# A change to a kernel

A Trainium2 kernel in raw Bass. Each change is traced through the code before it is run; then its result is given, and at the end why.

## The inputs

From the reference program:

~~~python
D_MODEL = 2048
BATCH = 1
SEQ = 512
DEPTH = 1
DEC_BATCH = 8
DEC_SEQ = 1
PAST_LEN = 4096
PAGE_SIZE = 128
GROUP_WIDTH = D_MODEL // 4
SSD_WIDTH = GROUP_WIDTH
SSD_HEAD_DIM = 64
SSD_HEADS = SSD_WIDTH // SSD_HEAD_DIM
SSD_GROUPS = 2
SSD_STATE = 64
SSD_CONV = 4
SSD_CHUNK = 128
XBC_WIDTH = SSD_WIDTH + 2 * SSD_GROUPS * SSD_STATE
S5_WIDTH = GROUP_WIDTH
S5_CH = 16
S5_GROUPS = S5_WIDTH // S5_CH
S5_STATE = 64
SC_WIDTH = GROUP_WIDTH
SC_CONV = 3
POOL_WIDTH = GROUP_WIDTH
POOL_WINDOWS = (2, 4, 8, 16)
POOL_GROUP = POOL_WIDTH // len(POOL_WINDOWS)
POOL_HIST = max(POOL_WINDOWS) - 1
N_MEM = 256
XA_HEADS = 4
XA_HEAD_DIM = D_MODEL // XA_HEADS
D_FF = 4 * D_MODEL
EPS = 1e-6
IN_SPLIT_SIZES = (SSD_WIDTH, XBC_WIDTH, SSD_HEADS, S5_WIDTH, SC_WIDTH, SC_WIDTH, SC_WIDTH, POOL_WIDTH)
IN_WIDTH = sum(IN_SPLIT_SIZES)
kernel_name = 'hymba_ssd_s5_conv_pool_step'
~~~

The reference program's inputs, by name, type and shape:

~~~text
x_prompt: float32 [1, 512, 2048]
x_sample: float32 [8, 1, 2048]
mem_prompt: float32 [1, 256, 2048]
state_ssd_conv: float32 [1, 8, 3, 768]
state_ssd: float32 [1, 8, 8, 64, 64]
state_s5_re: float32 [1, 8, 32, 64]
state_s5_im: float32 [1, 8, 32, 64]
state_sconv: float32 [1, 8, 2, 512]
state_pool: float32 [1, 8, 15, 512]
cache_mem_k: float32 [1, 8, 256, 4, 512]
cache_mem_v: float32 [1, 8, 256, 4, 512]
norm_mix_g: float32 [1, 2048]
w_in: float32 [1, 2048, 3848]
ssd_conv_w: float32 [1, 4, 768]
ssd_conv_b: float32 [1, 768]
ssd_dt_bias: float32 [1, 8]
ssd_a_log: float32 [1, 8]
ssd_d: float32 [1, 8]
s5_lam_re: float32 [1, 32, 64]
s5_lam_im: float32 [1, 32, 64]
s5_log_dt: float32 [1, 32]
s5_b_re: float32 [1, 32, 64, 16]
s5_b_im: float32 [1, 32, 64, 16]
s5_c_re: float32 [1, 32, 16, 64]
s5_c_im: float32 [1, 32, 16, 64]
s5_d: float32 [1, 512]
s5_w_glu: float32 [1, 512, 512]
s5_b_glu: float32 [1, 512]
sc_conv_w: float32 [1, 3, 512]
pool_w: float32 [1, 4, 128, 128]
pool_scale: float32 [1, 512]
mix_out_g: float32 [1, 2048]
w_out: float32 [1, 2048, 2048]
norm_xa_g: float32 [1, 2048]
norm_mem_g: float32 [1, 2048]
w_q: float32 [1, 2048, 2048]
w_k: float32 [1, 2048, 2048]
w_v: float32 [1, 2048, 2048]
w_o: float32 [1, 2048, 2048]
norm_mlp_g: float32 [1, 2048]
w_up: float32 [1, 2048, 8192]
w_down: float32 [1, 8192, 2048]
final_norm_g: float32 [2048]
~~~

## The kernel

This version passes the check below. Parts that the changes do not touch are left out, as marked.

~~~python
from contextlib import ExitStack
import numpy as np
import concourse.bass as bass
from concourse import mybir
from concourse.alu_op_type import AluOpType as ALU
F32 = mybir.dt.float32
F32R = mybir.dt.float32r
ACT = mybir.ActivationFunctionType
AX = mybir.AxisListType
P = 128
D = 2048
KT = D // P
SEQ = 512
NS = 8
TOK = SEQ + NS
HALF = TOK // 2
# ... lines 17 to 19 left out
DFF = 4 * D
# ... lines 21 to 24 left out
NC = SEQ // CH
NST = 16
XAH = 4
# ... lines 28 to 30 left out
PH = 15
# ... lines 32 to 39 stand in the diff
PI2_C = float(2 * np.pi - PI2_A - PI2_B)
# ... lines 41 to 43 left out
FIRST = (0, 2, 1, 3)
# ... lines 45 to 63 left out
    return c
# ... lines 65 to 82 stand in the diff
    pass
def build(nc, io, consts_ap, outs):
    xscr = nc.dram_tensor("xscr", [P, KT, TOK], F32, kind="Internal").ap()
    uscr = nc.dram_tensor("uscr", [IN_W, TOK], F32, kind="Internal").ap()
# ... lines 87 to 91 left out
    R_H = base
    R_A = R_H + KT * TOK * 4
    R_B = R_A + 2 * KT * TOK * 4
    R_W = R_B + 2 * KT * TOK * 4
    R_S = R_W + 10 * 4096
    here = {"at": R_S}
    def at(name, shape, off, dt=F32):
        return nc.alloc_sbuf_tensor_at(name, shape, dt, offset=off)
# ... lines 100 to 108 left out
    with ctx:
        def sem(name):
            return ctx.enter_context(nc.semaphore(name))
# ... lines 112 to 114 left out
        LO = KT * TOK * 4
# ... lines 116 to 121 left out
        q = at("q", [P, KT, TOK], R_A)
        oh = at("oh", [P, KT, TOK], R_B, F32R)
# ... lines 124 to 131 stand in the diff
        xnat = at("xnat", [P, 5, D], R_B)
        mnat = at("mnat", [P, 2, D], R_B + 40960)
# ... lines 134 to 144 left out
        sm = at("sm", [P, 24, NST], R_B + 12288)
# ... lines 146 to 152 left out
        BU = R_B + 32768
# ... lines 154 to 162 left out
        tb = at("tb", [P, NC, P], R_A + 33152)
# ... lines 164 to 178 left out
        pu = at("pu", [P, 2, PH + TOK + 1], BU + 8320)
# ... lines 180 to 188 left out
        zt = at("zt", [P, 2, TOK], BU + 21440)
# ... lines 190 to 200 left out
        ones = small("ones", [P, P])
        causal = small("causal", [P, P])
        mks = small("mks", [P, 112])
# ... lines 204 to 206 left out
        scw = small("scw", [P, 4, 3])
# ... lines 208 to 216 stand in the diff
        dwl = small("dwl", [P, KT, NH], F32R)
# ... lines 218 to 229 left out
        hsq = at("hsq", [P, TOK], here["at"])
# ... lines 231 to 234 left out
        lin = ctx.enter_context(nc.psum_tensor("lin", [P, 4, 512], F32))
        aux = ctx.enter_context(nc.psum_tensor("aux", [P, 4, 512], F32))
        s = Signals()
        s.cst_in = sem("cst_in")
        s.gain_in = sem("gain_in")
        s.gmix_in = sem("gmix_in")
        s.par_in = sem("par_in")
        s.x_in0 = sem("x_in0")
# ... lines 243 to 249 stand in the diff
        s.xs_st = sem("xs_st")
        s.raw0 = sem("raw0")
        s.raw1 = sem("raw1")
        s.w_hi = sem("w_hi")
        s.w_lo = sem("w_lo")
        s.pe_unit = sem("pe_unit")
        s.tile_free = sem("tile_free")
# ... lines 257 to 260 left out
        s.sq_done = sem("sq_done")
        s.ss_done = sem("ss_done")
        s.stat_mm = sem("stat_mm")
        s.inv_done = sem("inv_done")
# ... lines 265 to 300 left out
        s.pl_ev = sem("pl_ev")
# ... lines 302 to 313 stand in the diff
        s.dt_ask = sem("dt_ask")
        s.dt_act = sem("dt_act")
# ... lines 316 to 323 stand in the diff
        s.sm_ev = sem("sm_ev")
# ... lines 325 to 378 left out
        s.spv = sem("spv")
# ... lines 380 to 388 stand in the diff
        s.pe_own = sem("pe_own")
        s.act_own = sem("act_own")
# ... lines 391 to 403 stand in the diff
        def flat(t):
            return t[:].rearrange("p k n -> p (k n)")
        def lin_tile(b):
            return lin[:, 2 * b:2 * b + 2, 0:HALF]
        def kp(w):
# ... lines 409 to 414 stand in the diff
        block = ctx.enter_context(nc.Block())
        @block.sync
        def _(sp):
            def load_tokens(c):
# ... lines 419 to 425 stand in the diff
                    sp.wait_ge(s.w_lo, pos - 1)
                slot = FIRST[pos]
                sp.dma_start(raw[:, pos % 2, :].rearrange("p (k n) -> p k n", n=P),
                             kp(io["w_in"])[:, 8 * (slot % 2):8 * (slot % 2) + 8,
                                            C_U5 + P * (slot // 2):C_U5 + P * (slot // 2) + P]).then_inc(raw_rdy[pos % 2], 16)
            def load(T, slot, src, shape):
                sp.wait_ge(s.w_hi, 4 * T + (slot - 1))
                sp.wait_ge(s.w_lo, 4 * T + (slot - 1))
                dst = raw[:, slot % 2, :].rearrange("p (k n) -> p k n", n=shape)
                sp.dma_start(dst, src).then_inc(raw_rdy[slot % 2], 16)
            def load_pair(T, w, col, k0=0, turned=0):
                load_slots(T, w, col, range(4), k0, turned)
            def load_slots(T, w, col, slots, k0=0, turned=0):
                for slot in slots:
                    load(T, slot, kp(w)[:, bass.ds(k0 + 8 * ((slot + turned) % 2), 8), bass.ds(col + P * (slot // 2), P)], P)
            def dma(out, in_, sm):
                sp.dma_start(out, in_).then_inc(sm, 16)
# ... lines 443 to 481 left out
            def load_piece(hd, i):
# ... lines 483 to 492 left out
                src = io["cache_k" if kv == 0 else "cache_v"][b].rearrange("(m p) n -> p m n", p=P)
# ... lines 494 to 497 left out
            for hd in range(XAH):
# ... lines 499 to 516 left out
                elif hd == XAH - 2:
                    load_pair(T_O, io["w_o"], 0)
                for i in range(12, 16):
# ... lines 520 to 530 stand in the diff
                dma(outs["y_prompt"].rearrange("(t p) n -> p t n", p=P)[:, :, w], ynat[:, 0:4, w], s.out_st)
                dma(outs["y_sample"][:, w], ynat[0:NS, 4, w], s.out_st)
            sp.wait_ge(s.out_st, 16 * N_OUT)
        @block.gpsimd
        def _(pool):
            step = Steps(pool, s.pool_own)
            def lo_unit(T, slot):
                pool.wait_ge(s.w_hi, 4 * T + slot + 1)
# ... lines 539 to 566 left out
            for k in range(KT):
                pool.wait_ge(s.sq_done, k + 1)
# ... lines 569 to 575 left out
            for n in range(8, 52):
# ... lines 577 to 584 stand in the diff
            def hi_units(first, last, T0=T_KV):
                for g in range(first, last):
                    slot, n = g % 4, 4 * T0 + g
                    act.wait_ge(raw_rdy[slot % 2], 16 * (n // 2 + 1))
                    act.wait_ge(s.pe_unit, n - 3)
                    act.activation(whi[:, slot, :], raw[:, slot % 2, :], ACT.Copy).then_inc(s.w_hi, 1)
            def hi_first(pos):
                act.wait_ge(raw_rdy[pos % 2], 16 * (pos // 2 + 1))
                act.activation(whi[:, FIRST[pos], :], raw[:, pos % 2, :], ACT.Copy).then_inc(s.w_hi, 1)
            def hi_turn(T):
                hi_slots(T, range(4))
            def hi_slots(T, slots):
                for slot in slots:
                    act.wait_ge(raw_rdy[slot % 2], 32 * T + 16 * (slot // 2 + 1))
                    act.wait_ge(s.pe_unit, 4 * T + (slot - 3))
                    act.activation(whi[:, slot, :], raw[:, slot % 2, :], ACT.Copy).then_inc(s.w_hi, 1)
            def dma(out, in_, sm):
                act.dma_start(out, in_).then_inc(sm, 16)
# ... lines 603 to 611 stand in the diff
                    act.wait_ge(s.ss_done, n)
                act.activation(sqt[:], src, ACT.Square).then_inc(s.sq_done, 1)
            mov = {0: xh}
            act.wait_ge(s.gmix_in, 16)
            for k in range(KT):
                for pos in ((0, 1), (2,), (3,))[k] if k < 3 else ():
                    hi_first(pos)
                if k == 12:
                    act.wait_ge(s.par_in, 16 * N_PAR)
                    act.activation(dwh[:], dwt[:], ACT.Copy).then_inc(s.dt_hi, 1)
# ... lines 622 to 624 left out
            dma(xscr, xT[:], s.xs_st)
# ... lines 626 to 632 stand in the diff
            act.wait_ge(s.x_tr, KT)
            for i, g in enumerate(("s5_b_re", "s5_b_im")):
# ... lines 635 to 638 left out
            act.wait_ge(s.ss_done, KT)
# ... lines 640 to 666 left out
            def store_u(T):
                for t in (2 * T, 2 * T + 1):
                    act.wait_ge(s.tile_free, t + 1)
                    src = stg[:, t % 2, :] if t >= 6 else (sqt[:], ssq[:])[t % 2]
# ... lines 671 to 687 left out
            def load_short(i):
                for j, c0 in enumerate((C_C, C_HV, C_B)):
# ... lines 690 to 698 stand in the diff
            load_short(1)
# ... lines 700 to 821 left out
            for hd in range(NH):
                act.wait_ge(s.g_pre, hd + 1)
                act.activation(gm[:, hd % 2, :], gm[:, hd % 2, :], ACT.Exp).then_inc(s.g_exp, 1)
                if hd % 2 == 0:
                    i = hd // 2
# ... lines 827 to 833 stand in the diff
# ... lines 834 to 838 left out
            def mix_hi(k):
                act.activation(mixh[:, k, :], y[:, k, :], ACT.Copy).then_inc(s.split_hi, 1)
# ... lines 841 to 876 left out
            def residual_pair(m, n, t, mo, g):
                for i in range(2):
                    act.wait_ge(s.tile_free, t + (i + 1))
                    act.wait_ge(s.ss_done, n + i)
                    src = flat(h)[:, bass.ds(TOK * (m + i), TOK)]
                    act.activation(flat(mo)[:, bass.ds(TOK * (m + i), TOK)], src, ACT.Copy,
                                   scale=gains[:, g, bass.ds(m + i, 1)]).then_inc(s.split_hi, 1)
                    act.activation(sqt[:], src, ACT.Square).then_inc(s.sq_done, 1)
# ... lines 885 to 899 left out
            for hd in range(XAH):
                last = hd == XAH - 1
# ... lines 902 to 927 left out
            with act.Fori(0, 8) as p:
# ... lines 929 to 963 stand in the diff
                step(act.activation(ynat[:, 0:4, P * k:P * k + P],
                                    aux[:, 2 * (k % 2), :].rearrange("p (t n) -> p t n", t=4), ACT.Copy), s.f_nat)
# ... lines 966 to 969 left out
        def _(pe):
            step = Steps(pe, s.pe_own)
            def out_unit(T, i, half, t, hi, lo, ready, order):
                if half == 0 and not (isinstance(t, int) and t < 2):
                    pe.wait_ge(s.tile_free, t - 1)
                slot = 2 * i + half
                pe.wait_ge(s.w_lo, 4 * T + slot + 1)
                for n in range(8 * half, 8 * half + 8):
# ... lines 978 to 980 left out
                    wh = whi[:, slot, P * (k % 8):P * (k % 8) + P]
                    wl = wlo[:, slot, P * (k % 8):P * (k % 8) + P]
# ... lines 983 to 986 left out
                mm.then_inc(s.pe_unit, 1)
# ... lines 988 to 990 left out
            def pair(T, t, hi, lo, ready=None, order=range(KT)):
                out_tile(T, 0, t, hi, lo, ready, order)
                out_tile(T, 1, t + 1, hi, lo, ready, order)
# ... lines 994 to 1008 stand in the diff
                    for i in range(4):
                        pe.transpose(aux[:, b, P * i:P * i + P], xnat[:, i, P * k:P * k + P], idn[:])
                    pe.transpose(aux[:, b + 1, 0:NS], xnat[0:NS, 4, P * k:P * k + P], idn[0:NS, 0:NS]).then_inc(s.x_tr, 1)
                kk = k - 2
                if kk == 0:
                    pe.wait_ge(s.w_lo, 2)
                if kk == 8:
                    pe.wait_ge(s.w_lo, 4)
                if kk >= 0:
                    pe.wait_ge(s.split_lo, kk + 1)
                    for i in range(2):
                        slot = 2 * i + kk // 8
                        wh = whi[:, slot, P * (kk % 8):P * (kk % 8) + P]
                        wl = wlo[:, slot, P * (kk % 8):P * (kk % 8) + P]
                        for part, (w, m) in enumerate(((wh, xh), (wh, xl), (wl, xh))):
                            for f in range(2):
                                mm = pe.matmul(lin[:, 2 * i + f, 0:HALF], w, m[:, kk, HALF * f:HALF * f + HALF],
                                               start=(kk == 0 and part == 0), stop=(kk == KT - 1 and part == 2))
                        if kk == 7 and i == 0:
# ... lines 1028 to 1034 stand in the diff
                for n, (w, m) in enumerate(((dwh, xh), (dwh, xl), (dwl, xh))):
# ... lines 1036 to 1228 left out
            mm.then_inc(s.tm_tr, 1)
# ... lines 1230 to 1236 stand in the diff
                    mm = pe.matmul(aux[:, 2 + g, P * c:P * c + P], xc[r:r + 64, 4, CH * c:CH * c + CH],
# ... lines 1238 to 1241 left out
            for j in range(4):
# ... lines 1243 to 1246 left out
                else:
# ... lines 1248 to 1255 stand in the diff
                if i >= 1:
# ... lines 1257 to 1339 left out
            with pe.Fori(1, 8) as p:
                pair(p + T_O, 2 * p + O_O, oh, ol)
# ... lines 1342 to 1356 stand in the diff
                if k >= 2:
# ... lines 1358 to 1364 left out
        def _(v):
            step = Steps(v, s.dve_own)
            def tt(out, a, b, op, sm=None):
                step(v.tensor_tensor(out, a, b, op), sm)
# ... lines 1369 to 1373 left out
            def stt(out, a, sc, b, op0, op1, sm=None):
                step(v.scalar_tensor_tensor(out=out, in0=a, scalar=sc, in1=b, op0=op0, op1=op1), sm)
            def cp(out, a, sm=None):
                step(v.tensor_copy(out, a), sm)
# ... lines 1378 to 1398 left out
            def evict_u(t):
# ... lines 1400 to 1407 left out
                    out = stg[:, t % 2, :]
# ... lines 1409 to 1416 stand in the diff
# ... lines 1417 to 1618 left out
            v.wait_ge(s.tm_tr, 1)
# ... lines 1620 to 1627 stand in the diff
                   causal[:].unsqueeze(1).to_broadcast([P, NC, CH]), ALU.mult, s.sm_ev)
            short_conv(2)
            short_conv(3)
            for j in range(4):
                v.wait_ge(s.ea_act, j + 1)
                cp(decs[:, j, :], gm[:, j % 2, CH - 1:SEQ:CH])
# ... lines 1634 to 1640 stand in the diff
                n = PH + SEQ
                src, dst = u, a
                for d in range(i + 1):
                    sh, lo = 1 << d, PH - (w - (2 << d))
                    tt(dst[:, lo:n], src[:, lo:n], src[:, lo - sh:n - sh], ALU.add)
                    src, dst = dst, (b if dst is a else a)
# ... lines 1647 to 1772 left out
            def residual_pair(T, m, n, lo, g):
                for i in range(2):
                    v.wait_ge(s.pe_unit, 4 * T + (2 * i + 2))
                    w = bass.ds(TOK * (m + i), TOK)
                    ht = flat(h)[:, w]
                    tt(halves(ht), lin_tile(i), halves(ht), ALU.add, s.tile_free)
                    if lo is not None:
                        v.wait_ge(s.split_hi, n + (i + 1))
                        stt(flat(lo[0])[:, w], ht, gains[:, g, bass.ds(m + i, 1)], flat(lo[1])[:, w].bitcast(F32),
                            ALU.mult, ALU.subtract, s.split_lo)
                    if n is not None:
                        v.wait_ge(s.sq_done, (4 * KT if lo is None else 0) + n + (i + 1))
                        tt(ssq[:], ssq[:], sqt[:], ALU.add, s.ss_done)
# ... lines 1786 to 1863 left out
# ... lines 1864 to 1899 stand in the diff
                stt(h[:, k, :], h[:, k, :], gains[:, 5, k:k + 1], rB[:], ALU.mult, ALU.mult, s.f_ev)
# ... lines 1901 to 1914 left out
_SHORT = {"mem_prompt": "mem", "cache_mem_k": "cache_k", "cache_mem_v": "cache_v"}
# ... lines 1916 to 1925 left out
def kernel(**inputs):
# ... lines 1927 to 1929 left out
    arrays, io = {}, {}
    for name, shape in _IN.items():
        a = np.ascontiguousarray(inputs[name]).reshape(shape)
        arrays["in_" + name] = a
        io[_SHORT.get(name, name)] = nc.dram_tensor("in_" + name, shape, mybir.dt.from_np(a.dtype), kind="ExternalInput").ap()
# ... lines 1935 to 1940 left out
~~~

## The check

Each version is built for the chip and then run in the instruction-level simulator with its race detector on. The run must end, and the outputs must be finite and agree with the reference within bounds. A version can fail by a data race, a semaphore race, a deadlock, NaN or inf, wrong values, a read of memory that it has not written, or a refusal by the build. The simulator fills memory that was never written with NaN and refuses most reads of bytes that still belong to an earlier tile.

## Change 1, to the kernel above

~~~diff
--- before.py
+++ after.py
@@ -32,8 +32,13 @@
 C_Z, C_XBC, C_DT, C_U5, C_B, C_C, C_HV, C_POOL = 0, 512, 1280, 1288, 1800, 2312, 2824, 3336
 IN_W = 3848
 T_KV, T_OUT, T_Q, T_O, T_MLP = 15, 31, 39, 47, 55
-N_CHUNK = DFF // D
-T_END = T_MLP + 16 * N_CHUNK
+C_FF = 1024
+N_CHUNK = DFF // C_FF
+N_UP, N_DN = 4, 8
+U_MLP, U_C = 4 * T_MLP, 4 * N_UP + 7 * N_DN
+L_C = 4 * N_UP + 5 * N_DN
+F_C = 2 * N_UP + 3 * N_DN
+R_C = 32 * N_UP + 16 * (N_DN // 2)
 O_KV, O_OUT, O_Q, O_O, O_MLP = 30, 38, 54, 70, 86
 PI2_A = 6.28125
 PI2_B = float((np.float32(2 * np.pi - PI2_A).view(np.uint32) & np.uint32(0xFFFFE000)).view(np.float32))
@@ -65,18 +70,22 @@
 class Steps:
     def __init__(self, eng, own):
         self.eng, self.own, self.n, self.loop_i, self.per = eng, own, {}, [], {}
-    def __call__(self, ins, sem=None):
+    def __call__(self, ins, sem=None, first=None):
         sem = sem or self.own
         ins.then_inc(sem, 1)
         self.n[sem] = self.n.get(sem, 0) + 1
         at = self.n[sem]
-        for i, per in self.loop_i:
+        for i, per, _ in self.loop_i:
             at = i * per.get(sem, 0) + at
+        if first:
+            self.eng.wait_ge(*first)
         self.eng.wait_ge(sem, at)
     def enter(self, i, per):
-        self.loop_i.append((i, {s: c for s, c in per}))
+        self.loop_i.append((i, {s: c for s, c in per}, dict(self.n)))
     def leave(self, turns):
-        _, per = self.loop_i.pop()
+        _, per, before = self.loop_i.pop()
+        for k, v in self.n.items():
+            assert v - before.get(k, 0) == per.get(k, 0), (k, v, before.get(k, 0), per.get(k, 0))
         for k, c in per.items():
             self.n[k] = self.n.get(k, 0) + c * (turns - 1)
 class Signals:
@@ -124,8 +133,11 @@
         ol = at("ol", [P, KT, TOK], R_B + LO, F32R)
         mh = at("mh", [P, KT, TOK], R_A, F32R)
         ml = at("ml", [P, KT, TOK], R_A + LO, F32R)
-        fh = at("fh", [P, KT, TOK], R_B, F32R)
-        fl = at("fl", [P, KT, TOK], R_B + LO, F32R)
+        fh = at("fh", [P, 7, 4, HALF], R_B, F32R)
+        fl = at("fl", [P, 7, 4, HALF], R_B + 7 * 4 * HALF * 4, F32R)
+        uu = at("uu", [P, 8, HALF], R_B + 2 * 7 * 4 * HALF * 4)
+        sqf = at("sqf", [P, 2, TOK], R_A)
+        ssf = at("ssf", [P, TOK], R_A + 2 * TOK * 4)
         raw = at("raw", [P, 2, 1024], R_W)
         whi = at("whi", [P, 4, 1024], R_W + 8192, F32R)
         wlo = at("wlo", [P, 4, 1024], R_W + 8192 + 16384, F32R)
@@ -208,9 +220,15 @@
         c4 = small("c4", [P, 4, 4])
         dtb = small("dtb", [NH, 4])
         rB = small("rB", [P, TOK])
+        W2 = here["at"]
+        rawb = at("rawb", [P, 2, 1024], W2)
+        s1 = at("s1", [P, 4, P], W2 + 8192)
+        s2 = at("s2", [P, 4, P], W2 + 10240)
+        ck = at("ck", [P, 3, HALF], W2 + 12288)
+        c_p1, c_p5, c_u2, c_u3 = ck[:, 0, :], ck[:, 1, :], ck[:, 2, :], uu[:, 7, :]
+        assert W2 + 12288 + 3 * HALF * 4 <= 229344
         ssq = small("ssq", [P, TOK])
         sqt = small("sqt", [P, TOK])
-        upr = at("upr", [P, TOK], here["at"])
         dtr = small("dtr", [NH, TOK])
         dwt = small("dwt", [P, KT, NH])
         dwh = small("dwh", [P, KT, NH], F32R)
@@ -243,7 +261,6 @@
         s.x_in1 = sem("x_in1")
         s.x_in2 = sem("x_in2")
         s.x_in3 = sem("x_in3")
-        s.x_in4 = sem("x_in4")
         s.mem_in = sem("mem_in")
         s.st_in = sem("st_in")
         s.s5_in = sem("s5_in")
@@ -302,12 +319,9 @@
         s.cv_in0 = sem("cv_in0")
         s.sc_in0 = sem("sc_in0")
         s.sc_in1 = sem("sc_in1")
-        s.pu0 = sem("pu0")
-        s.pu1 = sem("pu1")
-        s.z_in0 = sem("z_in0")
-        s.z_in1 = sem("z_in1")
+        s.pz_in0 = sem("pz_in0")
+        s.pz_in1 = sem("pz_in1")
         s.sel_in = sem("sel_in")
-        s.cst2_in = sem("cst2_in")
         s.cv_in1 = sem("cv_in1")
         s.cv_acc = sem("cv_acc")
         s.cv_act = sem("cv_act")
@@ -316,8 +330,6 @@
         s.dt_done = sem("dt_done")
         s.tm_tr = sem("tm_tr")
         s.tm_ev = sem("tm_ev")
-        s.tb_tr = sem("tb_tr")
-        s.tb_ev = sem("tb_ev")
         s.xt_tr = sem("xt_tr")
         s.xt_ev = sem("xt_ev")
         s.sc_mm = sem("sc_mm")
@@ -380,9 +392,14 @@
         s.po_ev = sem("po_ev")
         s.so_tr = sem("so_tr")
         s.so_ev = sem("so_ev")
-        s.up_sq = sem("up_sq")
         s.hid_hi = sem("hid_hi")
         s.hid_lo = sem("hid_lo")
+        s.rawb0 = sem("rawb0")
+        s.rawb1 = sem("rawb1")
+        s.w_sum = sem("w_sum")
+        s.w_lod = sem("w_lod")
+        s.c_cp = sem("c_cp")
+        s.up_u = sem("up_u")
         s.f_ev = sem("f_ev")
         s.f_tr = sem("f_tr")
         s.f_nat = sem("f_nat")
@@ -391,13 +408,13 @@
         s.dve_own = sem("dve_own")
         s.pool_own = sem("pool_own")
         raw_rdy = (s.raw0, s.raw1)
-        x_in = (s.x_in0, s.x_in1, s.x_in2, s.x_in3, s.x_in4)
+        rawb_rdy = (s.rawb0, s.rawb1)
+        x_in = (s.x_in0, s.x_in1, s.x_in2, s.x_in3)
         pj = (s.pj0, s.pj1)
         kv_out = (s.kv0, s.kv1)
         cv_in = (s.cv_in0, s.cv_in1)
         sc_in = (s.sc_in0, s.sc_in1)
-        pu_in = (s.pu0, s.pu1)
-        z_in = (s.z_in0, s.z_in1)
+        pz_in = (s.pz_in0, s.pz_in1)
         pc_in = (s.pc0, s.pc1, s.pc2, s.pc3)
         def halves(t):
             return t.rearrange("p (a b) -> p a b", a=2)
@@ -409,6 +426,26 @@
             return w.rearrange("(k p) n -> p k n", p=P)
         def copied(k):
             return k + 1 + (k + 1) // 4
+        def blocks(buf):
+            k1, k2 = (buf[:, k, :].rearrange("p (k n) -> p k n", k=4) for k in range(2))
+            return k1[:, :, 0:P], k2[:, :, 0:P], k1[:, :, P:2 * P], k2[:, :, P:2 * P]
+        def sources(buf):
+            a11, a12, a21, a22 = blocks(buf)
+            return a11, s1[:], s2[:], a11, a21, a12, a22
+        def slot7(t, i):
+            return t[:, i // 2, 512 * (i % 2):512 * (i % 2) + 512]
+        def quad(t):
+            return t.rearrange("p (k n) -> p k n", k=4)
+        raws = (raw, rawb)
+        def banks(par):
+            return ((lin[:, 0, 0:HALF], lin[:, 1, 0:HALF], lin[:, 2, 0:HALF]) if par == 0 else
+                    (lin[:, 3, 0:HALF], aux[:, 0, 0:HALF], aux[:, 1, 0:HALF]))
+        def hcol(m, f):
+            return flat(h)[:, bass.ds(TOK * m + HALF * f, HALF)]
+        def up_n(c, p, slot):
+            return U_C * c + 4 * p + (U_MLP + slot + 1)
+        def dn_n(c, q, i):
+            return U_C * c + 7 * q + (U_MLP + 4 * N_UP + i + 1)
         def in_row(t):
             return C_U5 + P * t if t < 20 else P * (t - 20)
         ctx.enter_context(nc.allow_non_contiguous_dma(reason="small parameters and states"))
@@ -419,7 +456,7 @@
                 sp.dma_start(xnat[:, 0:4, 512 * c:512 * c + 512],
                              io["x_prompt"].rearrange("(t p) n -> p t n", p=P)[:, :, 512 * c:512 * c + 512]).then_inc(x_in[c], 16)
             load_tokens(0)
-            sp.dma_start(xnat[0:NS, 4, :], io["x_sample"]).then_inc(x_in[4], 16)
+            sp.dma_start(xnat[0:NS, 4, :], io["x_sample"]).then_inc(x_in[0], 16)
             def load_first(pos):
                 if pos >= 2:
                     sp.wait_ge(s.w_hi, pos - 1)
@@ -520,11 +557,51 @@
                     load_piece(hd, i)
             with sp.Fori(1, 8) as p:
                 load_pair(p + T_O, io["w_o"], 256 * p)
-            with sp.Fori(0, N_CHUNK) as c:
-                with sp.Fori(0, 8) as p:
-                    load_pair(16 * c + p + T_MLP, io["w_up"], 2048 * c + 256 * p)
-                with sp.Fori(0, 8) as p:
-                    load_pair(16 * c + p + (T_MLP + 8), io["w_down"], 256 * p, 16 * c)
+            def load_up(c, p):
+                for slot in range(4):
+                    if isinstance(p, int) and slot < 2:
+                        if slot == 0:
+                            sp.wait_ge(s.w_lo, L_C * c + U_MLP - 5 * 1)
+                        else:
+                            sp.wait_ge(s.w_lod, 16 * c - 2)
+                    else:
+                        sp.wait_ge(s.w_lo, L_C * c + 4 * p + (U_MLP + slot - 1))
+                    sp.dma_start(raw[:, slot % 2, :].rearrange("p (k n) -> p k n", n=P),
+                                 kp(io["w_up"])[:, 8 * (slot % 2):8 * (slot % 2) + 8,
+                                                bass.ds(C_FF * c + P * p + 512 * (slot // 2), P)]
+                                 ).then_inc(raw_rdy[slot % 2], 16)
+            def load_down(c, q, par):
+                for k in range(2):
+                    if isinstance(q, int) and q == 0:
+                        sp.wait_ge(s.w_lo, L_C * c + (U_MLP + 4 * N_UP - 1 + k))
+                    elif k == 0:
+                        sp.wait_ge(s.w_lo, L_C * c + 5 * q + (U_MLP + 4 * N_UP - 5))
+                    else:
+                        sp.wait_ge(s.w_lod, 16 * c + 2 * q - 2)
+                    src = kp(io["w_down"])[:, bass.ds(8 * c + 4 * k, 4), bass.ds(256 * q, 256)]
+                    sp.dma_start(raws[par][:, k, :].rearrange("p (k n) -> p k n", n=256),
+                                 src).then_inc((raw_rdy, rawb_rdy)[par][k], 16)
+            def load_chunk(c, first):
+                for p in range(1):
+                    if first:
+                        load_slots(T_MLP, io["w_up"], 0, (0, 1))
+                        for slot in (2, 3):
+                            sp.wait_ge(s.w_lo, U_MLP + slot - 1)
+                            sp.dma_start(raw[:, slot % 2, :].rearrange("p (k n) -> p k n", n=P),
+                                         kp(io["w_up"])[:, 8 * (slot % 2):8 * (slot % 2) + 8, 512:512 + P]
+                                         ).then_inc(raw_rdy[slot % 2], 16)
+                    else:
+                        load_up(c, 0)
+                with sp.Fori(1, N_UP) as p:
+                    load_up(c, p)
+                load_down(c, 0, 0)
+                load_down(c, 1, 1)
+                with sp.Fori(1, N_DN // 2) as r:
+                    load_down(c, 2 * r, 0)
+                    load_down(c, 2 * r + 1, 1)
+            load_chunk(0, True)
+            with sp.Fori(1, N_CHUNK) as c:
+                load_chunk(c, False)
             for c in range(4):
                 sp.wait_ge(s.f_nat, copied(4 * c + 3))
                 w = slice(512 * c, 512 * c + 512)
@@ -577,8 +654,24 @@
                 lo_unit(2 + n // 4, n % 4)
                 if n - 4 in S5_AT and S5_AT.index(n - 4) + 2 < NST:
                     table(S5_AT.index(n - 4) + 2)
-            with pool.Fori(T_KV, T_END) as T:
+            with pool.Fori(T_KV, T_MLP) as T:
                 lo_turn(T)
+            def lo_up(c, p):
+                for slot in range(4):
+                    pool.wait_ge(s.w_hi, up_n(c, p, slot))
+                    pool.tensor_tensor(wlo[:, slot, :], raw[:, slot % 2, :], whi[:, slot, :].bitcast(F32),
+                                       ALU.subtract).then_inc(s.w_lo, 1)
+            def lo_down(c, q, par):
+                for i, src in enumerate(sources(raws[par])[0:5]):
+                    pool.wait_ge(s.w_hi, dn_n(c, q, i))
+                    pool.tensor_tensor(quad(slot7(wlo, i)), src, quad(slot7(whi, i)).bitcast(F32),
+                                       ALU.subtract).then_inc(s.w_lo, 1)
+            with pool.Fori(0, N_CHUNK) as c:
+                with pool.Fori(0, N_UP) as p:
+                    lo_up(c, p)
+                with pool.Fori(0, N_DN // 2) as r:
+                    lo_down(c, 2 * r, 0)
+                    lo_down(c, 2 * r + 1, 1)
         @block.scalar
         def _(act):
             step = Steps(act, s.act_own)
@@ -603,9 +696,9 @@
             dma(idn[:], consts_ap[:, 0:128], s.cst_in)
             for i, g in enumerate(("norm_mix_g", "mix_out_g", "norm_xa_g", "norm_mem_g", "norm_mlp_g", "final_norm_g")):
                 dma(gains[:, i, :], io[g].rearrange("(k p) -> p k", p=P), s.gain_in if i else s.gmix_in)
-            dma(ones[:], consts_ap[:, 128:256], s.cst2_in)
-            dma(causal[:], consts_ap[:, 256:384], s.cst2_in)
-            dma(mks[:], consts_ap[:, 384:496], s.cst2_in)
+            dma(ones[:], consts_ap[:, 128:256], s.gain_in)
+            dma(causal[:], consts_ap[:, 256:384], s.gain_in)
+            dma(mks[:], consts_ap[:, 384:496], s.gain_in)
             def split_tile(n, k, src, g):
                 act.activation(mov[n // KT][:, k, :], src, ACT.Copy, scale=gains[:, g, k:k + 1]).then_inc(s.split_hi, 1)
                 if n >= 1:
@@ -626,7 +719,7 @@
             def root(n):
                 act.wait_ge(s.inv_done, n + 1)
                 act.activation(rB[:], rB[:], ACT.Sqrt).then_inc(s.r_ready, 1)
-            act.wait_ge(s.gain_in, 16 * 5)
+            act.wait_ge(s.gain_in, 16 * 8)
             hi_slots(1, (0,))
             root(0)
             hi_slots(1, (1, 2, 3))
@@ -690,9 +783,9 @@
                     o = 2 if j == 0 else 0
                     dma(scb[:, i % 2, j, o:o + TOK], uscr[c0 + P * i:c0 + P * i + P, :], sc_in[i % 2])
             def load_pool(i):
-                dma(pu[:, i % 2, PH:PH + TOK], uscr[C_POOL + P * i:C_POOL + P * i + P, :], pu_in[i % 2])
+                dma(pu[:, i % 2, PH:PH + TOK], uscr[C_POOL + P * i:C_POOL + P * i + P, :], pz_in[i % 2])
             def load_z(i):
-                dma(zt[:, i % 2, :], uscr[C_Z + P * i:C_Z + P * i + P, :], z_in[i % 2])
+                dma(zt[:, i % 2, :], uscr[C_Z + P * i:C_Z + P * i + P, :], pz_in[i % 2])
             for i in range(6):
                 load_conv(i)
             load_short(0)
@@ -827,7 +920,7 @@
                     if i >= 2:
                         act.wait_ge(s.z_use, i - 1)
                         load_z(i)
-                    act.wait_ge(z_in[i % 2], 16 * (i // 2 + 1))
+                    act.wait_ge(pz_in[i % 2], 16 * (i // 2 + 3))
                     act.activation(zt[:, i % 2, :], zt[:, i % 2, :], ACT.Silu).then_inc(s.z_act, 1)
                 hi_units(49 + 2 * hd, 51 + 2 * hd - (hd == 7))
                 if 1 <= hd <= 4:
@@ -929,35 +1022,78 @@
                 hi_turn(p + (T_O + 1))
                 residual_pair(2 * p, 2 * p + 3 * KT, 2 * p + O_O, mh, 4)
             root(6)
-            def up_pair(c, p):
-                hi_turn(16 * c + p + (T_MLP + 1))
+            def hi_up(c, p, slot):
+                act.wait_ge(raw_rdy[slot % 2], R_C * c + 32 * p + (32 * T_MLP + 16 * (slot // 2 + 1)))
+                if isinstance(p, int):
+                    act.wait_ge(s.pe_unit, U_C * c + (U_MLP - 7 + min(2 * slot + 1, 6) + 1))
+                else:
+                    act.wait_ge(s.pe_unit, up_n(c, p - 1, slot))
+                act.activation(whi[:, slot, :], raw[:, slot % 2, :], ACT.Copy).then_inc(s.w_hi, 1)
+            def hi_down(c, q, r, par, i):
+                if i in (0, 5, 6):
+                    k = 0 if i == 0 else 1
+                    if par == 0:
+                        act.wait_ge(raw_rdy[k], R_C * c + 16 * r + (32 * T_MLP + 32 * N_UP + 16))
+                    else:
+                        act.wait_ge(rawb_rdy[k], 64 * c + 16 * r + 16)
+                else:
+                    act.wait_ge(s.w_sum, 32 * c + 4 * q + (0, 1, 3, 4, 2)[i])
+                if isinstance(q, int) and q == 0:
+                    act.wait_ge(s.pe_unit, up_n(c, N_UP - 1, i // 2))
+                else:
+                    act.wait_ge(s.pe_unit, dn_n(c, q - 1, i))
+                act.activation(quad(slot7(whi, i)), sources(raws[par])[i], ACT.Copy).then_inc(s.w_hi, 1)
+            def hidden_hi(c, p):
+                for g, (a, b) in enumerate(((0, 2), (2, 3), (3, 5), (5, 7))):
+                    act.wait_ge(s.up_u, 16 * c + 4 * p + (g + 1))
+                    act.activation(fh[:, a:b, bass.ds(p, 1), :].rearrange("p a b n -> p a (b n)"), uu[:, a:b, :],
+                                   ACT.Copy).then_inc(s.hid_hi, 1)
+            def keep(c, q, i, out, par, bank):
+                act.wait_ge(s.pe_unit, dn_n(c, q, i))
+                act.activation(out, banks(par)[bank], ACT.Copy).then_inc(s.c_cp, 1)
+            def down_period(c, q, par, after):
+                act.wait_ge(s.tile_free, F_C * c + 3 * q + (O_MLP + 2 * N_UP))
+                keep(c, q, 0, c_p1, par, 0)
+                after(0)
+                keep(c, q, 1, c_p5, par, 1)
+                after(1)
+                keep(c, q, 2, c_u2, par, 0)
+                after(2)
+                after(3)
+                keep(c, q, 4, c_u3, par, 0)
+                for i in (4, 5, 6):
+                    after(i)
+            def then_down(c, q, r, par):
+                return lambda i: hi_down(c, q, r, par, i)
+            def squares(m0):
                 for i in range(2):
-                    act.wait_ge(s.tile_free, 32 * c + 2 * p + (O_MLP + i + 1))
-                    step(act.activation(hsq[:], upr[:], ACT.Square), s.up_sq)
-                    act.activation(fh[:, bass.ds(2 * p + i, 1), :], hsq[:], ACT.Copy).then_inc(s.hid_hi, 1)
+                    act.wait_ge(s.tile_free, F_C * (N_CHUNK - 1) + 3 * (m0 // 2) + (O_MLP + 2 * N_UP + 3))
+                    act.wait_ge(s.ss_done, 4 * KT + max(m0 + i - 1, 0))
+                    act.activation(sqf[:, i, :], h[:, m0 + i, :], ACT.Square).then_inc(s.sq_done, 1)
+            def chunk(c, last):
+                with act.Fori(0, N_UP - 1) as p:
+                    for slot in range(4):
+                        hi_up(c, p + 1, slot)
+                    hidden_hi(c, p)
+                for i in range(7):
+                    hi_down(c, 0, 0, 0, i)
+                hidden_hi(c, N_UP - 1)
+                if not last:
+                    with act.Fori(0, N_DN // 2 - 1) as r:
+                        down_period(c, 2 * r, 0, then_down(c, 2 * r + 1, r, 1))
+                        down_period(c, 2 * r + 1, 1, then_down(c, 2 * r + 2, r + 1, 0))
+                    down_period(c, N_DN - 2, 0, then_down(c, N_DN - 1, N_DN // 2 - 1, 1))
+                    down_period(c, N_DN - 1, 1, lambda i: hi_up(c + 1, 0, {1: 0, 3: 1, 5: 2, 6: 3}[i]) if i in (1, 3, 5, 6) else None)
+                else:
+                    for q in range(N_DN):
+                        if q:
+                            squares(2 * q - 2)
+                        down_period(c, q, q % 2, then_down(c, q + 1, (q + 1) // 2, (q + 1) % 2) if q < N_DN - 1 else
+                                    lambda i: None)
+                    squares(2 * N_DN - 2)
             with act.Fori(0, N_CHUNK - 1) as c:
-                step.enter(c, [(s.up_sq, 16)])
-                with act.Fori(0, 8) as p:
-                    step.enter(p, [(s.up_sq, 2)])
-                    up_pair(c, p)
-                step.leave(8)
-                with act.Fori(0, 8) as p:
-                    hi_turn(16 * c + p + (T_MLP + 9))
-            step.leave(N_CHUNK - 1)
-            with act.Fori(0, 8) as p:
-                step.enter(p, [(s.up_sq, 2)])
-                up_pair(N_CHUNK - 1, p)
-            step.leave(8)
-            L = 16 * (N_CHUNK - 1)
-            def last_pair(p):
-                for i in range(2):
-                    act.wait_ge(s.tile_free, 2 * p + (O_MLP + 32 * (N_CHUNK - 1) + 16 + i + 1))
-                    act.wait_ge(s.ss_done, 2 * p + (4 * KT + i))
-                    act.activation(sqt[:], flat(h)[:, bass.ds(TOK * (2 * p + i), TOK)], ACT.Square).then_inc(s.sq_done, 1)
-            with act.Fori(0, 7) as p:
-                hi_turn(p + (T_MLP + L + 9))
-                last_pair(p)
-            last_pair(7)
+                chunk(c, False)
+            chunk(N_CHUNK - 1, True)
             root(7)
             for k in range(KT):
                 act.wait_ge(s.f_tr, k + 1)
@@ -994,15 +1130,14 @@
             def statistics(n, count, bank):
                 pe.wait_ge(s.ss_done, count)
                 for f in range(2):
-                    mm = pe.matmul(aux[:, bank + f, 0:HALF], ones[:], ssq[:, HALF * f:HALF * f + HALF],
+                    mm = pe.matmul(aux[:, bank + f, 0:HALF], ones[:], (ssf if n == 7 else ssq)[:, HALF * f:HALF * f + HALF],
                                    start=True, stop=True)
                 mm.then_inc(s.stat_mm, 1)
             pe.wait_ge(s.cst_in, 16)
-            pe.wait_ge(x_in[4], 16)
             for k in range(KT + 2):
                 if k < KT:
                     if k % 4 == 0:
-                        pe.wait_ge(x_in[k // 4], 16)
+                        pe.wait_ge(x_in[k // 4], 16 if k else 32)
                     if k >= 2:
                         pe.wait_ge(s.x_ev, k - 1)
                     b = 2 * (k % 2)
@@ -1028,7 +1163,7 @@
                             mm.then_inc(s.pe_unit, 1)
                         if kk == 15:
                             mm.then_inc(s.pe_unit, i + 1)
-            pe.wait_ge(s.cst2_in, 48)
+            pe.wait_ge(s.gain_in, 16 * 8)
             statistics(0, KT, 2)
             pe.wait_ge(s.dt_lo, 1)
             for kk in range(KT):
@@ -1230,7 +1365,7 @@
             pe.wait_ge(s.cv_act, 6)
             for c in range(NC):
                 mm = pe.transpose(aux[:, 1, P * c:P * c + P], xc[:, 4, CH * c:CH * c + CH], idn[:])
-            mm.then_inc(s.tb_tr, 1)
+            mm.then_inc(s.tm_tr, 1)
             for g in range(2):
                 r = 64 * g
                 for c in range(NC):
@@ -1248,8 +1383,7 @@
                     pe.wait_ge(s.ea_act, j - 1)
                 pe.matmul(aux[:, 2 + j % 2, :], selG[:, j, :], dtw[:, 3, 0:SEQ], start=True, stop=True).then_inc(s.ea_mm, 1)
             kv_units(17, 20)
-            pe.wait_ge(s.tm_ev, 1)
-            pe.wait_ge(s.tb_ev, 1)
+            pe.wait_ge(s.tm_ev, 2)
             pe.wait_ge(s.pl_in, 16)
             for i in range(4):
                 pe.wait_ge(s.mx_pool, i + 1)
@@ -1342,15 +1476,54 @@
             out_tile(T_MLP, 0, O_MLP, mh, ml, (s.split_lo, 3 * KT))
             statistics(6, 4 * KT, 2)
             out_tile(T_MLP, 1, O_MLP + 1, mh, ml, None)
-            with pe.Fori(1, 8) as p:
-                pair(p + T_MLP, 2 * p + O_MLP, mh, ml)
-            with pe.Fori(0, 8) as p:
-                pair(p + (T_MLP + 8), 2 * p + (O_MLP + 16), fh, fl, (s.hid_lo, 0))
+            def up_pair(c, p):
+                for i in range(2):
+                    for half in range(2):
+                        slot = 2 * i + half
+                        if half == 0:
+                            pe.wait_ge(s.tile_free, F_C * c + 2 * p + (O_MLP + i - 1))
+                        pe.wait_ge(s.w_lo, L_C * c + 4 * p + (U_MLP + slot + 1))
+                        for n in range(8 * half, 8 * half + 8):
+                            wh = whi[:, slot, P * (n % 8):P * (n % 8) + P]
+                            wl = wlo[:, slot, P * (n % 8):P * (n % 8) + P]
+                            for part, (w, m) in enumerate(((wh, mh), (wh, ml), (wl, mh))):
+                                for f in range(2):
+                                    mm = pe.matmul(lin[:, 2 * i + f, 0:HALF], w, m[:, n, HALF * f:HALF * f + HALF],
+                                                   start=(n == 0 and part == 0), stop=(n == KT - 1 and part == 2))
+                        mm.then_inc(s.pe_unit, 1)
+            def down_pair(c, q, par):
+                x, y_, z = banks(par)
+                pe.wait_ge(s.tile_free, F_C * c + 3 * q + (O_MLP + 2 * N_UP - 1))
+                for i, (bank, opens, copied_) in enumerate(((x, True, 0), (y_, True, 0), (x, False, 1), (y_, False, 2),
+                                                            (x, False, 3), (z, True, 0), (x, False, 4))):
+                    if i < 5:
+                        pe.wait_ge(s.w_lo, L_C * c + 5 * q + (U_MLP + 4 * N_UP + i + 1))
+                    else:
+                        pe.wait_ge(s.w_lod, 16 * c + 2 * q + (i - 4))
+                    if copied_:
+                        pe.wait_ge(s.c_cp, 32 * c + 4 * q + copied_)
+                    if i == 5:
+                        pe.wait_ge(s.tile_free, F_C * c + 3 * q + (O_MLP + 2 * N_UP))
+                    for k in range(4):
+                        if par == 0 and k == 3:
+                            pe.wait_ge(s.hid_lo, 16 * c + (12 + (1, 1, 2, 3, 3, 4, 4)[i]))
+                        wh = slot7(whi, i)[:, P * k:P * k + P]
+                        wl = slot7(wlo, i)[:, P * k:P * k + P]
+                        for part, (w, m) in enumerate(((wh, fh), (wh, fl), (wl, fh))):
+                            mm = pe.matmul(bank, w, m[:, i, k, :], start=(opens and k == 0 and part == 0),
+                                           stop=(k == 3 and part == 2), skip_group_check=True)
+                    mm.then_inc(s.pe_unit, 1)
+            def down(c):
+                with pe.Fori(0, N_DN // 2) as r:
+                    down_pair(c, 2 * r, 0)
+                    down_pair(c, 2 * r + 1, 1)
+            with pe.Fori(1, N_UP) as p:
+                up_pair(0, p)
+            down(0)
             with pe.Fori(1, N_CHUNK) as c:
-                with pe.Fori(0, 8) as p:
-                    pair(16 * c + p + T_MLP, 32 * c + 2 * p + O_MLP, mh, ml)
-                with pe.Fori(0, 8) as p:
-                    pair(16 * c + p + (T_MLP + 8), 32 * c + 2 * p + (O_MLP + 16), fh, fl, (s.hid_lo, 16 * c))
+                with pe.Fori(0, N_UP) as p:
+                    up_pair(c, p)
+                down(c)
             statistics(7, 5 * KT, 2)
             for k in range(KT):
                 pe.wait_ge(s.f_ev, k + 1)
@@ -1409,8 +1582,7 @@
                 tt(halves(out), lin_tile(t % 2), halves(rB[:]), ALU.mult, s.tile_free)
             evict_u(0)
             evict_u(1)
-            v.wait_ge(s.cst2_in, 48)
-            v.wait_ge(s.gain_in, 16 * 5)
+            v.wait_ge(s.gain_in, 16 * 8)
             v.wait_ge(s.xs_st, 16)
             step(v.tensor_copy(sm[:, 23, :], s5p[:, 5, :]), s.s5_ask)
             v.wait_ge(s.s5_act, 1)
@@ -1620,8 +1792,8 @@
             src = aux[:, 0, 0:128].rearrange("p (c j h) -> p c j h", c=NC, j=4)
             for j in range(3):
                 ts(tm[:, j, :, :], src[:, :, j, :], -1.0 if j == 2 else 1.0, sm=s.tm_ev if j == 2 else None)
-            v.wait_ge(s.tb_tr, 1)
-            cp(tb[:].rearrange("p a b -> p (a b)"), aux[:, 1, :], s.tb_ev)
+            v.wait_ge(s.tm_tr, 2)
+            cp(tb[:].rearrange("p a b -> p (a b)"), aux[:, 1, :], s.tm_ev)
             for g in range(2):
                 v.wait_ge(s.sc_mm, g + 1)
                 tt(smk[:, g, :, :], aux[:, 2 + g, :].rearrange("p (a b) -> p a b", a=NC),
@@ -1634,7 +1806,7 @@
                 tt(cj[:, j, :], xc[:, 5, 0:SEQ], gm[:, j % 2, :], ALU.mult, s.cj_ev)
             evict_kv(1)
             def pool_rows(i, w):
-                v.wait_ge(pu_in[i % 2], 16 * (i // 2 + 1))
+                v.wait_ge(pz_in[i % 2], 16 * (i // 2 + 1))
                 u = pu[:, i % 2, :]
                 step(v.memset(u[:, 0:PH], 0.0))
                 a, b = pt2[:, 0, :], pt2[:, 1, :]
@@ -1864,36 +2036,117 @@
             residual(T_O, 3 * KT, (ml, mh), 4)
             inverse(6, D, 2)
             v.wait_ge(s.r_ready, 7)
-            def up_pair(T, c, p):
+            def up_pair(c, p):
+                def take(i, b, bank, sm=None):
+                    stt(uu[:, b, :], lin[:, bank, 0:HALF], 0.0, rB[:, HALF * i:HALF * i + HALF], ALU.max, ALU.mult, sm)
+                def square(b):
+                    tt(uu[:, b, :], uu[:, b, :], uu[:, b, :], ALU.mult)
+                def hidden_lo(g, a, b):
+                    v.wait_ge(s.hid_hi, 16 * c + 4 * p + (g + 1))
+                    w = (slice(None), slice(a, b), bass.ds(p, 1), slice(None))
+                    step(v.tensor_tensor(fl[w].rearrange("p a b n -> p a (b n)"), uu[:, a:b, :],
+                                         fh[w].bitcast(F32).rearrange("p a b n -> p a (b n)"), ALU.subtract), s.hid_lo,
+                         (s.inv_done, 7) if g == 3 else None)
+                v.wait_ge(s.pe_unit, up_n(c, p, 1))
+                take(0, 0, 0)
+                take(1, 6, 1, s.tile_free)
+                square(0)
+                square(6)
+                tt(uu[:, 1, :], uu[:, 6, :], uu[:, 0, :], ALU.subtract, s.up_u)
+                hidden_lo(0, 0, 2)
+                v.wait_ge(s.pe_unit, up_n(c, p, 3))
+                take(1, 3, 3)
+                square(3)
+                tt(uu[:, 2, :], uu[:, 3, :], uu[:, 1, :], ALU.subtract, s.up_u)
+                take(0, 5, 2, s.tile_free)
+                hidden_lo(1, 2, 3)
+                tt(uu[:, 4, :], uu[:, 3, :], uu[:, 6, :], ALU.subtract, s.up_u)
+                square(5)
+                tt(uu[:, 6, :], uu[:, 5, :], uu[:, 2, :], ALU.subtract, s.up_u)
+                hidden_lo(2, 3, 5)
+                hidden_lo(3, 5, 7)
+            def lo_read(c, q, i):
+                if isinstance(q, int) and q == 0:
+                    v.wait_ge(s.w_lo, L_C * c + U_MLP)
+                else:
+                    v.wait_ge(s.w_lo, L_C * c + 5 * q + (U_MLP + 4 * N_UP + i - 4))
+            def sums(c, q, r, par, part):
+                a11, a12, a21, a22 = blocks(raws[par])
+                if part == 0:
+                    for k in range(2):
+                        if par == 0:
+                            v.wait_ge(raw_rdy[k], R_C * c + 16 * r + (32 * T_MLP + 32 * N_UP + 16))
+                        else:
+                            v.wait_ge(rawb_rdy[k], 64 * c + 16 * r + 16)
+                    lo_read(c, q, 1)
+                    tt(s1[:], a21, a22, ALU.add, s.w_sum)
+                    tt(a21, a11, a21, ALU.subtract, s.w_sum)
+                elif part == 1:
+                    lo_read(c, q, 2)
+                    tt(s2[:], s1[:], a11, ALU.subtract, s.w_sum)
+                else:
+                    v.wait_ge(s.w_lo, L_C * c + 5 * q + (U_MLP + 4 * N_UP + 1))
+                    tt(a11, a12, s2[:], ALU.subtract, s.w_sum)
+            def lo_down(c, q, par):
+                for i in (5, 6):
+                    v.wait_ge(s.w_hi, dn_n(c, q, i))
+                    tt(quad(slot7(wlo, i)), sources(raws[par])[i], quad(slot7(whi, i)).bitcast(F32), ALU.subtract, s.w_lod)
+            def kept(c, q, n, buf, m, f):
+                v.wait_ge(s.c_cp, 32 * c + 4 * q + n)
+                tt(hcol(m, f), hcol(m, f), buf, ALU.add)
+            def product(c, q, i, bank, m, f):
+                v.wait_ge(s.pe_unit, dn_n(c, q, i))
+                tt(hcol(m, f), bank, hcol(m, f), ALU.add, s.tile_free)
+            def down_pair(c, q, par, nxt):
+                x, y_, z = banks(par)
+                m0, m1 = 2 * q, 2 * q + 1
+                lo_down(c, q, par)
+                kept(c, q, 1, c_p1, m0, 0)
+                if nxt:
+                    sums(*nxt, 0)
+                kept(c, q, 2, c_p5, m1, 1)
+                if nxt:
+                    sums(*nxt, 1)
+                kept(c, q, 3, c_u2, m0, 1)
+                product(c, q, 3, y_, m0, 1)
+                if nxt:
+                    sums(*nxt, 2)
+                kept(c, q, 4, c_u3, m1, 1)
+                product(c, q, 5, z, m0, 0)
+                product(c, q, 6, x, m1, 0)
+            def norm_add(m0):
                 for i in range(2):
-                    v.wait_ge(s.pe_unit, 4 * T + (2 * i + 2))
-                    n = 16 * c + 2 * p
-                    stt(halves(upr[:]), lin_tile(i), 0.0, halves(rB[:]), ALU.max, ALU.mult, s.tile_free)
-                    v.wait_ge(s.hid_hi, n + (i + 1))
-                    w = bass.ds(TOK * (2 * p + i), TOK)
-                    tt(flat(fl)[:, w], hsq[:], flat(fh)[:, w].bitcast(F32), ALU.subtract, s.hid_lo)
-            per_up = [(s.tile_free, 2), (s.hid_lo, 2)]
+                    v.wait_ge(s.sq_done, 4 * KT + m0 + i + 1)
+                    if m0 + i == 0:
+                        cp(ssf[:], sqf[:, 0, :], s.ss_done)
+                    else:
+                        tt(ssf[:], ssf[:], sqf[:, i, :], ALU.add, s.ss_done)
+            def chunk(c, last):
+                n_up = [(s.tile_free, 2), (s.up_u, 4), (s.hid_lo, 4), (s.dve_own, 6)]
+                with v.Fori(0, N_UP - 1) as p:
+                    step.enter(p, n_up)
+                    up_pair(c, p)
+                    step.leave(N_UP - 1)
+                for part in range(3):
+                    sums(c, 0, 0, 0, part)
+                up_pair(c, N_UP - 1)
+                if not last:
+                    with v.Fori(0, N_DN // 2 - 1) as r:
+                        step.enter(r, [(s.tile_free, 6), (s.w_sum, 8), (s.w_lod, 4), (s.dve_own, 8)])
+                        down_pair(c, 2 * r, 0, (c, 2 * r + 1, r, 1))
+                        down_pair(c, 2 * r + 1, 1, (c, 2 * r + 2, r + 1, 0))
+                        step.leave(N_DN // 2 - 1)
+                    down_pair(c, N_DN - 2, 0, (c, N_DN - 1, N_DN // 2 - 1, 1))
+                    down_pair(c, N_DN - 1, 1, None)
+                else:
+                    for q in range(N_DN):
+                        down_pair(c, q, q % 2, (c, q + 1, (q + 1) // 2, (q + 1) % 2) if q < N_DN - 1 else None)
+                        norm_add(2 * q)
             with v.Fori(0, N_CHUNK - 1) as c:
-                step.enter(c, [(s.hid_lo, 16), (s.tile_free, 32)])
-                with v.Fori(0, 8) as p:
-                    step.enter(p, per_up)
-                    up_pair(16 * c + p + T_MLP, c, p)
-                    step.leave(8)
-                with v.Fori(0, 8) as p:
-                    step.enter(p, [(s.tile_free, 2)])
-                    residual_pair(16 * c + p + (T_MLP + 8), 2 * p, None, None, None)
-                    step.leave(8)
+                step.enter(c, [(s.tile_free, F_C), (s.up_u, 16), (s.hid_lo, 16), (s.w_sum, 32), (s.w_lod, 16), (s.dve_own, 56)])
+                chunk(c, False)
                 step.leave(N_CHUNK - 1)
-            L = N_CHUNK - 1
-            with v.Fori(0, 8) as p:
-                step.enter(p, per_up)
-                up_pair(p + (T_MLP + 16 * L), L, p)
-                step.leave(8)
-            step(v.memset(ssq[:], 0.0))
-            with v.Fori(0, 8) as p:
-                step.enter(p, [(s.tile_free, 2), (s.ss_done, 2)])
-                residual_pair(p + (T_MLP + 16 * L + 8), 2 * p, 2 * p, None, None)
-                step.leave(8)
+            chunk(N_CHUNK - 1, True)
             inverse(7, D, 2)
             v.wait_ge(s.r_ready, 8)
             for k in range(KT):
~~~

### Trace

1. Hunks in order.
 - Constants: 1024-wide chunks, N_CHUNK 8, U_C=16+56=72, L_C=16+40=56, F_C=8+24=32, R_C=128+64=192.
 - `Steps`: a `first` wait and an assert in `leave`.
 - SBUF: `fh`, `fl`, `uu` in R_B; `sqf`, `ssf` in R_A; `rawb`, `s1`, `s2`, `ck` from W2 over `ssq`, `sqt` and later smalls; `upr` gone.
 - Semaphores: `x_in4`, `pu*`, `z_in*`, `cst2_in`, `tb_tr`, `tb_ev`, `up_sq` go; `pz_in*`, `rawb*`, `w_sum`, `w_lod`, `c_cp`, `up_u` come.
 - SP: new up and down loads. Pool: `lo_up`, `lo_down`. ACT: `hi_up`, `hi_down`, `hidden_hi`, `keep`, `squares`. PE: seven-product down on lin 0-2 or lin 3, aux 0-1. DVE: sums, kept, products, norm.
 - Front end: merged waits for x, gains and constants, pool/z loads, tm/tb.

2. Merged front-end semaphores. `x_in0` gets two loads, and its wait is `16 if k else 32`, the full count. `gain_in` gets 5+3 loads and every printed wait is 16*8. The Trainium skill says only the full DMA count proves landing, and these are full counts. `tm_tr` rises to 1 and 2 on PE only, `tm_ev` to 1 and 2 on DVE only; the waits 1, 2 and 2 have single sources.

3. `pz_in[i%2]`: pool 0 and 2 give 16 and 32, z 0 and 2 give 48 and 64; the waits are `16*(i//2+1)` and `16*(i//2+3)`. Could z(0) fill the count for pool(2)? That needs load_z(0) issued before pool(2) has landed. The issue points are in left-out lines, so this stays open; the +3 at least fits pools first.

4. Space. `fh` is 7*4*260*4=29120, `fl` the same, `uu` 8320: sum 66560, exactly R_B's 2*16*520*4. `rawb`..`ck` take 15408 bytes from W2, guarded by the assert. rB is allocated before W2, so it is untouched. Is `ssq` still in use when `rawb` arrives? The first load_down(0,1,1) waits w_lo≥220+16, which needs hi_up(0,3), which needs pe_unit of up 2, issued after `statistics(6, 4 * KT, 2)`. Matmuls complete in order, so that read is over. Lines 218-229 are left out, so the smalls lying there cannot be named.

5. Algebra. Sources: a11, s1=a21+a22, s2=s1-a11, a11:=a12-s2, a21:=a11-a21, a12, a22. Moving: uu0=b11, uu1=b12-b11, uu2=b22-uu1, uu3=b22, uu4=b22-b12, uu5=b21, uu6=b21-uu2. Bank x holds P1, then +P6, +P7, then a22*uu6, which is -P4. Bank y holds P5+P3, z holds P2. DVE adds P1 and P2 to (m0,0), U2 and y to (m0,1), P5 and U3 to (m1,1), x to (m1,0). These are Winograd's four outputs. uu4 reads uu6 before uu6 is overwritten. The up columns P*p+512*half match the down rows 8c+4k.

6. raw loads. Each p adds 32 to each `raw_rdy`, each even q adds 16: 192=R_C. Down q=0, k=0 waits w_lo +15, so slots 0 and 2 of p=3 are read. q=2, k=0 waits 5*2-5=5, all five lo of q=0; k=1 waits w_lod≥2, both DVE lo of q=0. The next chunk's slot 0 waits 56c+220-5, all of q=6; slot 1 waits 16c-2. Each wait also implies the hi copies and sums, since lo waits w_hi and hi waits w_sum. No two loads on one semaphore are in flight together.

7. In-place sums. Writing a11 waits w_lo 5q+236+1, after product 0's lo. s1 for q waits 5(q-1)+2 and s2 waits 5(q-1)+3, past Pool's reads of the old ones. ACT takes w_sum 1,3,4,2 for i=1..4, matching the order s1, a21, s2, a11.

8. Weight slots. hi_down q=0 waits up unit `i // 2` of p=3, the unit using that half slot. Later q waits dn_n(q-1,i). At the chunk turn slots 0..3 wait for 2, 4, 6 and 7 of the last seven units, covering slot7 pairs (0,1), (2,3), (4,5), (6). lo writers follow w_hi, so they inherit that order.

9. PSUM. Down q=0 waits tile_free 7, freeing lin 0,1; lin 2 waits 8 at i=5. q=1 waits 10; lin 3 was freed at 8. q=2 waits 13, so all three products of q=0 are read. Each reopening of x or y waits c_cp 1,2,3,4, so ACT's bank read is over before PE writes. Up of the next chunk waits 32(c+1)-1 for lin 0,1 and 32(c+1) for lin 2,3. Only one start matmul opens each bank, so the has_written rule the Trainium skill gives for accumulation holds.

10. hidden buffers. Is fl of p=2 ordered before q=0, i=0, k=2? hid_lo is waited only at k==3. tile_free 7 comes from up 3's `take(1, 6, 1, s.tile_free)`, which DVE issues after the stepped hidden_lo of p=2. That closes it. k=3 waits groups 1,1,2,3,3,4,4, matching (0,2),(2,3),(3,5),(5,7). Overwriting fh in the next chunk follows that chunk's PE up units.

11. Deadlock, middle period q. ACT: tile_free of q-1, keep 0, hi 0 of q+1, keep 1, hi 1 (w_sum 1). DVE: lo 5,6 of q (w_hi already there), kept 1, sums part 0, kept 2, part 1. ACT keep 2 then hi 2, hi 3 needs part 2; DVE reaches it after kept 3 and product 3, and PE's i=3 needs only c_cp 2. keep 4 then needs i=4, with c_cp 3 given. At q=0 ACT does hi_down before hidden_hi(3), while DVE does sums before up_pair(3); PE's up 3 needs tile_free 6 from up 2. No cycle.

12. `Steps` totals: up has own 6 (two takes, four squares), times 4 is 24; kept adds 32, giving 56. w_sum 4+28=32, w_lod 16, tile_free 32. Loop pairs 6, 8, 4, 8 agree. Left-out loops meeting the new assert are unseen. The `first` wait inv_done 7 is met by `inverse(6, D, 2)` already.

13. Tail. squares wait tile_free 8+3(q+1) of chunk 7 and ss_done for the two-deep `sqf`; PE has finished reading mh by then. norm_add waits sq_done 64+n and the first is a copy, so `ssf` is never read unwritten. ss_done reaches 80=5*KT. DVE reads one PSUM operand per instruction; GpSimd touches only SBUF.

14. Weighing: no printed wait fails. The riskiest new access is the in-place write of a11 while ACT and Pool split it, closed by the wait on w_lo 5q+U_MLP+17. What remains is the unseen order of load_z against load_pool, a possible semaphore race, and the unseen smalls under `ck`. The forecast is a pass.

Verdict before the run: it passes the check (chance of passing: 76 in 100).

### Result

The version passed the check. It also gave the right result on a Trainium2 chip.

## Why change 1 passed

A near version failed with a data race:

~~~text
RaceCondition: Single-core race (core 0)
WRITE(s1_149) without proper synchronization with prior op READ(s1_149) which is Pool instruction #356, but this WRITE is only synchronized with Pool instructions through #355.
Prior Instruction I-1617 :  PL TensorTensor wait:S[w_hi]>=R[Pool_tmp_1614] out=[dt.float32r@wlo_70_set+512:[[4096, 128], [1, 512]]] in=[dt.float32@s1_149_set:[[512, 128], [1, 512]], dt.float32@whi_69_set+512:[[4096, 128], [1, 512]]] op=AluOpType.subtract  update:S[w_lo]++1
[cut]
~~~

From that version to this one:

~~~diff
--- before.py
+++ after.py
@@ -2066,4 +2066,9 @@
                 hidden_lo(2, 3, 5)
                 hidden_lo(3, 5, 7)
+            def lo_read(c, q, i):
+                if isinstance(q, int) and q == 0:
+                    v.wait_ge(s.w_lo, L_C * c + U_MLP)
+                else:
+                    v.wait_ge(s.w_lo, L_C * c + 5 * q + (U_MLP + 4 * N_UP + i - 4))
             def sums(c, q, r, par, part):
                 a11, a12, a21, a22 = blocks(raws[par])
@@ -2074,7 +2079,9 @@
                         else:
                             v.wait_ge(rawb_rdy[k], 64 * c + 16 * r + 16)
+                    lo_read(c, q, 1)
                     tt(s1[:], a21, a22, ALU.add, s.w_sum)
                     tt(a21, a11, a21, ALU.subtract, s.w_sum)
                 elif part == 1:
+                    lo_read(c, q, 2)
                     tt(s2[:], s1[:], a11, ALU.subtract, s.w_sum)
                 else:
~~~

The fragile place is the reuse of the single `s1` and `s2` buffers. DVE builds the sums for period q while Pool may still be forming `wlo` slots 1 and 2 of period q-1 from the old sums. `lo_read(c, q, 1)` waits for `w_lo` at `L_C * c + 5 * q + (U_MLP + 4 * N_UP + i - 4)`, that is 236+5(q-1)+2 for c=0: Pool's slot 1 subtraction of q-1 is complete. `lo_read(c, q, 2)` asks one more for `s2`. For q=0 the wait is `L_C * c + U_MLP`, the whole previous chunk.

The near version lacked both calls. Its message names a Pool read of `s1_149` with output `wlo_70_set+512`, which is `slot7(wlo, 1)`. The unordered write is likely `tt(s1[:], a21, a22, ALU.add, s.w_sum)`. "Only synchronized with Pool instructions through #355" fits: the last earlier DVE wait on `w_lo` is likely the `sums` part 2 wait of the previous period, which covers only slot 0, one instruction before #356. The rule comes from the message: an overwrite must be ordered after the other engine's read. Pool's own wait on `w_hi` also puts ACT's read of `s1` before that count.

The trace in hindsight. The forecast was right. Step 7 decided it: "s1 for q waits 5(q-1)+2 and s2 waits 5(q-1)+3" recounts correctly and is what the near version lacked. Step 14 ranked the in-place a11 write as riskiest, a neighbouring hazard on the same buffers' path; its count, 5q+237 for chunk 0, is also right. The pass settles for the checker the doubts of step 3 (`load_z` against `load_pool` on `pz_in`), step 4 (the unseen smalls under `rawb` to `ck`) and step 12 (left-out loops under the new assert); those three rested on lines left out.

To carry over. When a change lets one engine refill a single scratch buffer each period while another engine reads it, count whether the refill waits for the last reader's increment of the previous period, including the first period of each outer trip.
